# A change to a kernel

A Trainium2 kernel in raw Bass. Each change is traced through the code before it is run; then its result is given, and at the end why.

## The inputs

From the reference program:

~~~python
D_MODEL = 1024
BATCH = 1
SEQ = 512
DEPTH = 1
CHUNK = 64
N_MEM = 256
A_HEADS = 8
A_HEAD_DIM = 64
A_WIDTH = A_HEADS * A_HEAD_DIM
DECAY_LORA = 64
AAA_LORA = 64
GATE_LORA = 128
LNX_EPS = 64e-5
B_BLOCKS = 8
B_WIDTH = 512
B_BLOCK_DIM = B_WIDTH // B_BLOCKS
B_CONV = 4
LRU_C = 8.0
X_HEADS = 4
X_HEAD_DIM = D_MODEL // X_HEADS
D_FF = 2816
FFN_CONV = 3
NORM_EPS = 1e-6
RWKV_COLS = 3 * A_WIDTH + DECAY_LORA + AAA_LORA + GATE_LORA
P_IN = RWKV_COLS + 2 * B_WIDTH + 2 * D_MODEL
DEPTH_2 = 2
DEEPNORM_ALPHA = (2 * DEPTH_2) ** 0.25
DEEPNORM_BETA = (8 * DEPTH_2) ** -0.25
LN_EPS = 1e-5
RMS_EPS = 1e-6
NUM_BUCKETS = 32
REL_MAX_DIST = 2048
REL_HEADS = 4
GDN_HEADS = 6
GDN_DK = 128
GDN_DV = 128
GDN_CONV = 4
GDN_CHUNK = 64
GDN_QK = GDN_HEADS * GDN_DK
GDN_V = GDN_HEADS * GDN_DV
SWA_CONFIGS = ((128, 1), (512, 4), (2048, 16))
SWA_GROUPS = len(SWA_CONFIGS)
SWA_HEADS = 4
SWA_HEAD_DIM = 64
SWA_BLOCK = 128
SWA_QKV = SWA_GROUPS * SWA_HEADS * SWA_HEAD_DIM
DIFF_HEADS = 4
def setup_inputs(seed=0):
    out = dict(first_inputs(seed))
    for name, value in second_inputs(seed + 1).items():
        if name != "x":
            out[name + "_2"] = value
    return out
def setup_inputs(seed=0):
    import zlib
    import numpy as np
    out = dict(_drawn_inputs(seed))
    spreads = {}
    factors = {'k_k': 8.0,
     'k_a': 2.711,
     'lnx_g': 3.281,
     'lnx_b': 8.0,
     'conv_b_b': 3.028,
     'b_rg_a': 8.0,
     'b_rg_x': 8.0,
     'norm_x_g': 8.0,
     'norm_mem_g': 6.599,
     'ffn_conv_b': 4.787,
     'rel_bias_2': 4.539,
     'gdn_norm_w_2': 5.49,
     'diff_lambda_2': 8.0,
     'diff_norm_w_2': 6.988,
     'gla_w_gate_2': 3.25,
     'gla_b_gate_2': 8.0,
     'gla_norm_w_2': 7.445,
     'ffn_conv_b_2': 6.484}
    for name, (base, spread) in spreads.items():
        noise = np.random.default_rng([zlib.crc32(name.encode()), seed]).standard_normal(out[name].shape)
        drawn = base * np.exp(spread * noise) if base else spread * noise
        out[name] = jnp.asarray(drawn.astype(out[name].dtype))
    for name, factor in factors.items():
        out[name] = (out[name] * factor).astype(out[name].dtype)
    return out
~~~

## The kernel

This version passes the check below. Parts that the changes do not touch are left out, as marked.

~~~python
from contextlib import ExitStack, contextmanager
import math
import numpy as np
import concourse.bass as bass
from concourse import mybir
F32 = mybir.dt.float32
F32R = mybir.dt.float32r
ALU = mybir.AluOpType
ACT = mybir.ActivationFunctionType
AX_X = mybir.AxisListType.X
P = 128
S, D = 512, 1024
NT, ND = S // P, D // P
# ... lines 14 to 51 left out
    at = np.cumsum([0] + [len(x) for x in parts])
# ... lines 53 to 87 left out
    def at(self, name, kb, *shape, dtype=F32):
        STAGES[0] += 1
        return self.nc.alloc_sbuf_tensor_at(f"{name}_{STAGES[0]}", list(shape), dtype,
                                            offset=self.base + int(kb * 1024))
# ... lines 92 to 97 left out
class Weights:
# ... lines 99 to 106 left out
        self.source, self.order, self.after, self.unit, self.groups = [], {}, {}, {}, {}
# ... lines 108 to 134 left out
        self.after[name, n] = len(self.source)
# ... lines 136 to 143 left out
        self.after[name, g] = len(self.source)
# ... lines 145 to 173 left out
    def split_low(self, eng, end, on=None):
        while self.lows < min(len(self.source), end):
# ... lines 176 to 178 left out
            (on or self.nc.vector).tensor_tensor(self.low[c % SPLIT][:, 0:w], self.raw[c % RAW][:, 0:w],
                                                 self.high[c % SPLIT][:, 0:w].bitcast(F32),
                                                 ALU.subtract).then_inc(self.low_done, 1)
# ... lines 182 to 227 left out
    def sums_rows(self, pe, PS, name, g, tokens, high, low, after=None):
# ... lines 229 to 248 left out
class Fold:
    def __init__(self, nc, R, prefix, x, gain, high, low, sq, acc, rstd, var):
        self.nc, self.x, self.gain, self.high, self.low = nc, x, gain, high, low
        self.S = {n: R[prefix + n] for n in FOLD}
        self.sq, self.acc, self.rstd, self.var = sq, acc, rstd, var
    def act(self, act, k):
        self.nc.scalar.activation(self.high[:, k, :], self.x[:, k, :], ACT.Copy,
                                  scale=self.gain[:, k:k + 1]).then_inc(self.S["high_ok"], 1)
        if k >= 2:
            act.wait_ge(self.S["acc_ok"], k - 1)
        self.nc.scalar.activation(self.sq[k % 2][:], self.x[:, k, :], ACT.Square).then_inc(self.S["sq_ok"], 1)
    def dve(self, dve, k):
        dve.wait_ge(self.S["high_ok"], k + 1)
        self.nc.vector.scalar_tensor_tensor(self.low[:, k, :], self.x[:, k, :], self.gain[:, k:k + 1],
                                            self.high[:, k, :].bitcast(F32), ALU.mult,
                                            ALU.subtract).then_inc(self.S["low_ok"], 1)
    def pool(self, pool, k):
        pool.wait_ge(self.S["sq_ok"], k + 1)
# ... lines 267 to 272 left out
    def pe(self, pe, C):
        pe.wait_ge(self.S["acc_ok"], ND - 1)
        self.nc.tensor.matmul(self.var, C["over_d"][:], self.acc[:], start=True, stop=False)
        pe.wait_ge(self.S["sq_ok"], ND)
        self.nc.tensor.matmul(self.var, C["over_d"][:], self.sq[(ND - 1) % 2][:], start=False,
                              stop=True).then_inc(self.S["var_ok"], 1)
    def act_rstd(self, act, C):
        act.wait_ge(self.S["var_ok"], 1)
        self.nc.scalar.activation(self.rstd[:], self.var, ACT.Ln, bias=C["rms_eps"][:, 0:1]).then_inc(
            self.S["rstd_ok"], 1)
        act.wait_ge(self.S["rstd_ok"], 1)
        self.nc.scalar.activation(self.rstd[:], self.rstd[:], ACT.Exp, scale=-0.5).then_inc(self.S["rstd_ok"], 1)
FOLD = ("high_ok", "low_ok", "sq_ok", "acc_ok", "var_ok", "rstd_ok")
class LayerNorm:
    def __init__(self, nc, R, prefix, x, ready, gain, minus_gain, bias, high, low, arena, PS):
        self.nc, self.x, self.ready, self.gain, self.bias, self.high, self.low = nc, x, ready, gain, bias, high, low
        self.S = {n: R[prefix + n] for n in LN}
        self.minus_gain = minus_gain
# ... lines 291 to 307 stand in the diff
        self.nc.scalar.activation(self.sq[k % 2][:], self.x[:, k, :], ACT.Square).then_inc(self.S["sq_ok"], 1)
    def pool_half(self, pool):
        for k in range(2):
            self.ready(pool, k)
        self.nc.gpsimd.tensor_tensor(self.half[:], self.x[:, 0, :], self.x[:, 1, :], ALU.add).then_inc(
            self.S["half_ok"], 1)
        for k in (2, 3):
            self.ready(pool, k)
            pool.wait_ge(self.S["half_ok"], k - 1)
            self.nc.gpsimd.tensor_tensor(self.half[:], self.half[:], self.x[:, k, :], ALU.add).then_inc(
                self.S["half_ok"], 1)
    def pool(self, pool, k):
        gp = self.nc.gpsimd
        pool.wait_ge(self.S["zc_ok"], k + 1)
        if k == 0:
            gp.tensor_copy(self.sum[:], self.x[:, 0, :]).then_inc(self.S["sum_ok"], 1)
            pool.wait_ge(self.S["sq_ok"], 1)
            gp.tensor_copy(self.squares[:], self.sq[0][:]).then_inc(self.S["squares_ok"], 1)
        else:
            pool.wait_ge(self.S["sum_ok"], k)
            gp.tensor_tensor(self.sum[:], self.sum[:], self.x[:, k, :], ALU.add).then_inc(self.S["sum_ok"], 1)
            pool.wait_ge(self.S["sq_ok"], k + 1)
            pool.wait_ge(self.S["squares_ok"], k)
            gp.tensor_tensor(self.squares[:], self.squares[:], self.sq[k % 2][:], ALU.add).then_inc(
                self.S["squares_ok"], 1)
    def pe_centre(self, pe, C):
        pe.wait_ge(self.S["half_ok"], 3)
        self.nc.tensor.matmul(self.centre, C["over_half"][:], self.half[:], start=True, stop=True).then_inc(
            self.S["centre_ok"], 1)
# ... lines 337 to 347 stand in the diff
    def act_stats(self, act, C):
        act.wait_ge(self.S["e1_ok"], 1)
        self.nc.scalar.activation(self.mean2[:], self.e1, ACT.Square).then_inc(self.S["mean2_ok"], 1)
        act.wait_ge(self.S["var_ok"], 1)
        self.nc.scalar.activation(self.rstd[:], self.mean2[:], ACT.Ln, bias=C["ln_eps"][:, 0:1]).then_inc(
# ... lines 353 to 373 stand in the diff
        self.nc.scalar.activation(self.high[:, k, :], self.x[:, k, :], ACT.Identity,
                                  bias=self.bias[:, k:k + 1]).then_inc(self.S["high_ok"], 1)
    def dve_low(self, dve, k):
        dve.wait_ge(self.S["scaled"], k + 1)
        dve.wait_ge(self.S["high_ok"], k + 1)
# ... lines 379 to 390 stand in the diff
    sems = [nc.alloc_semaphore(f"{name}_{STAGES[0]}") for name in names]
    with nc.Block(no_gpsimd_drain=True) as block:
        yield block, dict(zip(names, sems, strict=True))
    nc.clear_and_free_semaphores(sems)
    nc.all_engine_barrier(sem_only=True)
def split_high(nc, act, src, high, k, done):
    nc.scalar.activation(high[:, k, :], src[:, k, :], ACT.Copy).then_inc(done, 1)
def split_low(nc, dve, src, high, low, k, high_done, done):
    dve.wait_ge(high_done, k + 1)
    nc.vector.tensor_tensor(low[:, k, :], src[:, k, :], high[:, k, :].bitcast(F32), ALU.subtract).then_inc(done, 1)
# ... lines 401 to 405 left out
def attention(nc, C, PS, items, width, values, loads=(), loaded=None):
    with stage(nc, "scores_ready", "logits_ready", "max_ready", "exp_ready", "probs_ready", "turned", "turned_sb",
               "pv_ready", "out_ready", "own") as (
            block, scores_ready, logits_ready, max_ready, exp_ready, probs_ready, turned, turned_sb, pv_ready,
            out_ready, own), Memory(nc) as mem:
# ... lines 411 to 460 left out
        def _(dve):
            steps = Steps(dve, own)
            def weigh(t):
# ... lines 464 to 468 left out
                if more:
# ... lines 470 to 473 left out
                    nc.vector.scalar_tensor_tensor(L[par][:, a:b], L[par][:, a:b], tot[:, par, 0:1], L[par][:, c:d],
                                                   ALU.mult, ALU.subtract).then_inc(probs_ready, 1)
# ... lines 476 to 478 left out
            for t in range(N + 1):
                if t < N:
# ... lines 481 to 484 left out
                    for i, (c, w, bank, pc, bias) in enumerate(it["logits"]):
                        dst, src = L[par][:, c:c + w], PS[2 * par + bank][:, pc:pc + w]
                        if bias is None:
                            ins = nc.vector.tensor_scalar(dst, src, it["scale"], None, ALU.mult)
                        else:
                            ins = nc.vector.scalar_tensor_tensor(dst, src, it["scale"], bias, ALU.mult, ALU.add)
# ... lines 491 to 505 left out
        def _(act):
            for t in range(N + 2):
                if t < N:
                    it, par = items[t], t % 2
                    act.wait_ge(max_ready, t + 1)
                    for i, (a, b) in enumerate(it["softmaxes"]):
                        ins = nc.scalar.activation(L[par][:, a:b], L[par][:, a:b], ACT.Exp, bias=nmax[:, par, i:i + 1],
# ... lines 513 to 535 left out
def causal_conv(nc, steps, dst, src, taps, bias, width):
    last = taps.shape[1] - 1
    steps.one(nc.vector.tensor_scalar(dst, src, taps[:, last:last + 1], bias, ALU.mult, ALU.add)
              if bias is not None else nc.vector.tensor_scalar(dst, src, taps[:, last:last + 1], None, ALU.mult))
# ... lines 540 to 545 left out
def gla_decays(nc, C, PS, GD, CU):
    with stage(nc, "projected", "act_done", "dve_done", "own_v", "own_a") as (
# ... lines 548 to 555 left out
        def _(act):
            steps = Steps(act, own_a)
            act.wait_ge(projected, 1)
            for n in range(2):
                steps(nc.scalar.activation(z[:, n, :], PS[n][:], ACT.Identity, bias=C["gla_b"][:, n:n + 1]))
# ... lines 561 to 566 left out
        def _(dve):
# ... lines 568 to 572 left out
            steps.one(nc.vector.tensor_tensor(z[:], z[:], e[:], ALU.subtract))
# ... lines 574 to 577 left out
def gla_chunk(nc, C, PS, Q, K, V, CU, ST, O, n):
# ... lines 579 to 581 left out
    with Memory(nc) as mem:
# ... lines 583 to 585 left out
        with stage(nc, "exponent", "expd", "own_v") as (block, exponent, expd, own_v):
            @block.vector
            def _(dve):
# ... lines 589 to 591 left out
                for i in range(subs):
                    m, w = n * P + i * GLA_SUB + GLA_SUB // 2 - 1, (i + 1) * GLA_SUB
                    mid = CU[:, :, m:m + 1]
                    steps(nc.vector.tensor_tensor(KH[:, i, :, 0:w], mid.broadcast_to([P, 2, w]), cu[:, :, 0:w],
                                                  ALU.subtract))
# ... lines 597 to 669 left out
def head_norm(nc, C, PS, O, heads, gain, factor=1.0, gate=None, turn=True):
    with stage(nc, "squared", "summed", "rstd_ok", "scaled", "own_v", "own_a") as (
# ... lines 672 to 675 left out
        def _(act):
# ... lines 677 to 687 left out
            steps(nc.scalar.activation(rs[:, heads - 1, :], PS[(heads - 1) % 4][:], ACT.Ln,
                                       bias=C["rms_eps"][:, 0:1]))
            steps.wait()
            for b in range(heads):
                nc.scalar.activation(rs[:, b, :], rs[:, b, :], ACT.Exp, scale=-0.5).then_inc(rstd_ok, 1)
# ... lines 693 to 700 left out
        def _(dve):
            steps = Steps(dve, own_v)
            for b in range(heads):
                dve.wait_ge(rstd_ok, b + 1)
                steps.one(nc.vector.tensor_scalar(rs[:, b, :], rs[:, b, :], gain[:, 0:1], factor, ALU.mult, ALU.mult))
                nc.vector.tensor_tensor(O[:, b, :], O[:, b, :], rs[:, b, :], ALU.mult).then_inc(scaled, 1)
            dve.wait_ge(scaled, heads)
# ... lines 708 to 728 left out
def mixer_region(nc, C, W, PS, A, E, x, constants, scratch, bias_row, rows_stored, gates, keep):
# ... lines 730 to 732 left out
    sq, acc, rstd = [E.at("sq", kb, P, S) for kb in (68, 70)], E.at("acc", 72, P, S), E.at("rstd", 74, P, S)
# ... lines 734 to 738 left out
    squares, norm = [E.at("k_square", kb, P, S) for kb in (82, 84)], [E.at("k_norm", kb, P, S) for kb in (86, 88)]
    scaled, gate = E.at("scaled", 98, P, S), [E.at("gate", kb, P, S) for kb in (90, 92, 94, 96)]
# ... lines 741 to 749 left out
    with region(nc, "gain", *(f"x{k}" for k in range(ND)), "constants", "filled", "raw_read", "conved", "gates", "ga",
# ... lines 751 to 755 left out
        def _(sp):
            sp.dma_start(table[0:32, :], A["rel_bias"]).then_inc(R["tables"], 16)
            sp.dma_start(hot[:], A["one_hot"]).then_inc(R["tables"], 16)
            sp.dma_start(C["norm_mix_g"][:], A["norm_mix_g"]).then_inc(R["gain"], 16)
# ... lines 760 to 771 left out
        def _(pe):
# ... lines 773 to 782 left out
            for i in range(4, len(blocks)):
                name, n = blocks[i]
                W.sums(pe, PS, name, [(n, 0)], high, low)
                if i in (5, 7, 9, 11):
# ... lines 787 to 790 left out
                    else:
                        pe.wait_ge(R["rstd_ok"], 1)
# ... lines 793 to 815 left out
        def _(act):
# ... lines 817 to 822 left out
            act.wait_ge(R["gain"], 16)
# ... lines 824 to 830 left out
            for i, (name, n) in enumerate(blocks):
# ... lines 832 to 836 left out
                if i < 2 * NB and i % 2 == 0:
                    nc.scalar.activation(p[:], p[:], ACT.Identity, bias=C["b_in"][:, n:n + 1]).then_inc(
                        R["raw_read"], 1)
                elif i < 2 * NB:
                    nc.scalar.activation(YB[:, i // 2, :], p[:], ACT.Gelu_apprx_tanh,
                                         bias=C["b_in"][:, n:n + 1]).then_inc(R["raw_read"], 1)
# ... lines 843 to 851 left out
                else:
# ... lines 853 to 856 left out
                    nc.scalar.activation(gate[m % 4][:], p[:], ACT.Sigmoid, bias=C["b_gates"][:, m:m + 1]).then_inc(
# ... lines 858 to 870 left out
                if i in (6, 8, 10, 12):
                    k = (i - 6) // 2
                    act.wait_ge(R["gates"], k + 1)
                    nc.scalar.activation(ga[:, k, :], PS[6][:], ACT.Sigmoid, bias=C["b_rg_a"][:, k:k + 1]).then_inc(
                        R["ga"], 1)
                    nc.scalar.activation(gx[:, k, :], PS[7][:], ACT.Sigmoid, bias=C["b_rg_x"][:, k:k + 1]).then_inc(
# ... lines 877 to 894 left out
                if i in (14, 16, 18, 20):
                    j = (i - 14) // 2
                    act.wait_ge(R["lora"], j + 1)
                    if j == 0:
                        act.wait_ge(R["low_ok"], ND)
                        act.wait_ge(R["sq_ok"], ND)
                    nc.scalar.activation(LD[:, j, :], PS[6][:], ACT.Sigmoid, bias=C["w0"][:, j:j + 1]).then_inc(
                        R["gated"], 1)
                    nc.scalar.activation(BV[:, j, :], PS[7][:], ACT.Sigmoid, bias=C["a0"][:, j:j + 1]).then_inc(
                        R["gated"], 1)
                if i in (19, 20, 22, 23):
# ... lines 906 to 909 left out
                    nc.scalar.activation(squares[j % 2][:], KN[:, j, :], ACT.Square).then_inc(R["squared"], 1)
                if 22 <= i < 22 + NA:
# ... lines 912 to 915 left out
                    nc.scalar.activation(norm[j % 2][:], PS[6 + j % 2][:], ACT.Sqrt).then_inc(R["k_norm"], 1)
            act.wait_ge(R["raw_read"], len(blocks))
        @block.vector
        def _(dve):
            steps = Steps(dve, R["own"])
# ... lines 921 to 925 left out
            dve.wait_ge(R["rstd_ok"], 2)
# ... lines 927 to 942 left out
            def lambdas_end():
# ... lines 944 to 946 left out
                nc.vector.tensor_tensor(lam8, lam8, col[:, 2, :], ALU.subtract).then_inc(R["lam_dve"], 1)
# ... lines 948 to 1051 left out
    _, at = one_hot_positions()
# ... lines 1053 to 1061 left out
def merge_region(nc, C, W, PS, A, E, x, gates, keep):
# ... lines 1063 to 1078 left out
    with region(nc, "mem_in", "x_in", "g_in", "a_in", "b_in", "squashed", "mean", "centred", "bonus", "valued", "y_sq",
# ... lines 1080 to 1082 left out
        norm = Fold(nc, R, "", x, C["norm_x_g"], x_high, x_low, x_sq, x_acc, x_rstd, PS[6][:])
# ... lines 1084 to 1091 left out
        def _(pe):
            def mean(j):
# ... lines 1094 to 1123 left out
                    nc.tensor.matmul(PS[6][:, 0:NMEM], C["over_d"][:], mem_acc[:], start=True, stop=False)
                    pe.wait_ge(R["mem_sq"], ND)
                    nc.tensor.matmul(PS[6][:, 0:NMEM], C["over_d"][:], mem_sq[(ND - 1) % 2][:], start=False,
                                     stop=True).then_inc(R["mem_var"], 1)
# ... lines 1128 to 1186 left out
        def _(act):
# ... lines 1188 to 1200 left out
            def log(j, bank):
                act.wait_ge(R["var"], j + 1)
                nc.scalar.activation(M[:, 4 + j, :], PS[bank][:], ACT.Ln, bias=C["lnx_eps"][:, 0:1]).then_inc(
# ... lines 1204 to 1214 left out
            for part in range(parts):
# ... lines 1216 to 1224 left out
                if part == 5:
                    act.wait_ge(R["mem_var"], 1)
                    nc.scalar.activation(mem_rstd[:], PS[6][:, 0:NMEM], ACT.Ln, bias=C["rms_eps"][:, 0:1]).then_inc(
# ... lines 1228 to 1279 left out
        def _(dve):
            steps = Steps(dve, R["own"])
            W.split_low(dve, c0 + SPLIT)
            for j in range(NA):
                dve.wait_ge(R["mean"], j + 1)
                nc.vector.tensor_tensor(Y[:, j, :], Y[:, j, :], PS[6 + j % 2][:], ALU.subtract).then_inc(
                    R["centred"], 1)
            for kk in range(ND):
                dve.wait_ge(R["mem_high"], kk + 1)
                nc.vector.scalar_tensor_tensor(mem_low[:, kk, :], mem[:, kk, :], C["norm_mem_g"][:, kk:kk + 1],
                                               mem_high[:, kk, :].bitcast(F32), ALU.mult, ALU.subtract).then_inc(
                    R["mem_low"], 1)
            def scaled(j):
# ... lines 1293 to 1301 left out
            def y_split(j):
                dve.wait_ge(R["y_high"], j + 1)
                nc.vector.tensor_tensor(y_low[:, j, :], Y[:, j, :], y_high[:, j, :].bitcast(F32),
                                        ALU.subtract).then_inc(R["y_low"], 1)
            for part in range(parts):
# ... lines 1307 to 1312 left out
                if part in (5, 6):
                    for j in (2 * part - 10, 2 * part - 9):
                        dve.wait_ge(R["yb_high"], j + 1)
                        nc.vector.tensor_tensor(b_low[:, j, :], YB[:, j, :], b_high[:, j, :].bitcast(F32),
                                                ALU.subtract).then_inc(R["yb_low"], 1)
# ... lines 1318 to 1326 left out
            for n in range(ND):
# ... lines 1328 to 1342 left out
                if n:
                    dve.wait_ge(R["m_high"], n)
                    nc.vector.tensor_tensor(low[:, n - 1, :], first[(n - 1) % 2][:], high[:, n - 1, :].bitcast(F32),
                                            ALU.subtract).then_inc(R["m_low"], 1)
# ... lines 1347 to 1350 left out
            nc.vector.tensor_tensor(low[:, ND - 1, :], first[(ND - 1) % 2][:], high[:, ND - 1, :].bitcast(F32),
                                    ALU.subtract).then_inc(R["m_low"], 1)
# ... lines 1353 to 1362 left out
            dve.wait_ge(R["rstd_ok"], 2)
# ... lines 1364 to 1380 left out
def first_recurrence_region(nc, C, PS, A, E, x, M, KN, BV, Y):
# ... lines 1382 to 1392 left out
    def at(n, g):
        return G * n + g + 1
# ... lines 1395 to 1404 left out
    with region(nc, "a_sums", "t_sums", "tt_sums", "w_ready", "t_ready", "tt_ready", "masked", "v_turned", "ab", "ak", "rk_scored",
# ... lines 1406 to 1725 left out
        def _(dve):
            def exponents(n):
# ... lines 1728 to 1733 left out
                nc.vector.tensor_tensor(X0[:], CU[:, :, t], mid, ALU.subtract).then_inc(R["sub"], 1)
                nc.vector.tensor_tensor(X5[:], CU[:, :, t], LD[:, :, t], ALU.subtract).then_inc(R["sub"], 1)
                dve.wait_ge(R["sub"], 4 * n + 2)
                nc.vector.tensor_tensor(LD[:, :, t], X0[:], LD[:, :, t], ALU.subtract).then_inc(R["sub"], 1)
                if n:
                    dve.wait_ge(R["b_turned"], n)
                nc.vector.tensor_tensor(X3[:], last, CU[:, :, t], ALU.subtract).then_inc(R["sub"], 1)
# ... lines 1741 to 1794 left out
            def rhs(n):
# ... lines 1796 to 1800 left out
                nc.vector.tensor_tensor(R_[:], RI[n % 2][:], PS[6][:], ALU.subtract).then_inc(R["r"], 1)
# ... lines 1802 to 1833 left out
            nc.vector.tensor_tensor(C["gd_low"][:], w_gd[:], C["gd_high"][:].bitcast(F32), ALU.subtract).then_inc(
                R["filled"], 1)
            nc.vector.tensor_tensor(C["ba_low"][:], w_ba[:], C["ba_high"][:].bitcast(F32), ALU.subtract).then_inc(
                R["filled"], 1)
            dve.wait_ge(R["lam_exp"], 1)
            nc.vector.tensor_tensor(C["lam"][:], e[:, 0:1], e[:, 1:2], ALU.subtract).then_inc(R["lam"], 1)
# ... lines 1840 to 1923 left out
def recurrence_region(nc, C, PS, E, QKVZ, BETA, GAM, O, keep):
# ... lines 1925 to 1938 left out
    def at(n, g):
        return G * n + g + 1
# ... lines 1941 to 1944 left out
    with region(nc, "a_sums", "t_sums", "tt_sums", "spread", "betas", "kk", "kq", "k_turned", "v_turned", "t_turned",
# ... lines 1946 to 2128 left out
        def _(act):
# ... lines 2130 to 2233 left out
            nc.scalar.activation(sums[:, :, done], sums[:, :, done], ACT.Ln, bias=C["rms_eps"][:, 0:1]).then_inc(R["log"], 1)
# ... lines 2235 to 2239 left out
            for g in range(G):
                act.wait_ge(R["head_sums"], at(n, g))
                nc.scalar.activation(of(2, n, g), wide(6 + g), ACT.Ln, bias=C["rms_eps"][:, 0:1]).then_inc(R["log"], 1)
            act.wait_ge(R["log"], 1)
            nc.scalar.activation(sums[:, :, done], sums[:, :, done], ACT.Exp, scale=-0.5).then_inc(R["rstd"], 1)
            act.wait_ge(R["log"], 3)
            nc.scalar.activation(sums[:, :, end], sums[:, :, end], ACT.Exp, scale=-0.5).then_inc(R["rstd"], 1)
        @block.vector
        def _(dve):
            def decays(n, g):
# ... lines 2250 to 2254 left out
                nc.vector.tensor_tensor(tail[:, n, a:b], wide(6 + g)[:, :, P - 1], col[:, n, a:b],
                                        ALU.subtract).then_inc(R["tail_sub"], 1)
# ... lines 2257 to 2311 left out
            def rhs(n, g):
# ... lines 2313 to 2317 left out
                nc.vector.tensor_tensor(R_[:, a:b, :], VR[n % 2][:, a:b, :], wide(6 + g), ALU.subtract).then_inc(R["r"], 1)
# ... lines 2319 to 2371 left out
            dve.wait_ge(R["rstd"], 1)
            dve.wait_ge(R["og"], at(n, 1))
            nc.vector.tensor_tensor(O[:, 0:H, done], O[:, 0:H, done], rs[:, :, done], ALU.mult).then_inc(R["final"], 1)
            dve.wait_ge(R["rstd"], 2)
            nc.vector.tensor_tensor(O[:, 0:H, end], O[:, 0:H, end], rs[:, :, end], ALU.mult).then_inc(R["final"], 1)
            dve.wait_ge(R["final"], 2)
# ... lines 2378 to 2421 left out
def residual_region(nc, C, W, PS, A, x, o, keep):
# ... lines 2423 to 2427 left out
    sq, acc, rstd = [A.at("sq", kb, P, S) for kb in (8, 10)], A.at("acc", 12, P, S), A.at("rstd", 14, P, S)
# ... lines 2429 to 2433 left out
    taps, bias = C["ffn_conv_w"], C["ffn_conv_b"]
    with region(nc, "o_high", "o_low", "gate_ready", "conved", "silu", "squared", "summed", "sum_read", "head_ln",
# ... lines 2436 to 2487 left out
        def _(act):
# ... lines 2489 to 2510 left out
            def head_rstd(a, b):
# ... lines 2512 to 2514 left out
                nc.scalar.activation(rs[:], rs[:], ACT.Ln, bias=C["rms_eps"][:, 0:1]).then_inc(R["head_ln"], 1)
# ... lines 2516 to 2546 left out
            nc.scalar.activation(z[:], z[:], ACT.Identity, bias=C["gdn_dt"][:, 0:1]).then_inc(R["gate_act"], 1)
# ... lines 2548 to 2581 left out
        def _(dve):
            steps = Steps(dve, R["own"])
# ... lines 2584 to 2590 left out
            def product_low(i):
                dve.wait_ge(R["f_high"], i + 1)
                nc.vector.tensor_tensor(FL[:, i, :], g[i % 2][:], FH[:, i, :].bitcast(F32),
                                        ALU.subtract).then_inc(R["f_low"], 1)
# ... lines 2595 to 2600 left out
            dve.wait_ge(R["rstd_ok"], 2)
            for i in range(NF):
                W.split_low(dve, W.ahead("ffn_in", 2 * i))
                W.wait(dve, "ffn_in", 2 * i)
                W.freed(nc.vector.tensor_tensor(raw[:], W.bank(PS, "ffn_in", 2 * i)[:], rstd[:], ALU.mult),
# ... lines 2606 to 2609 left out
                causal_conv(nc, steps, g[i % 2][:], raw[:], taps[:, i, :], bias[:, i:i + 1],
# ... lines 2611 to 2615 left out
                W.freed(nc.vector.tensor_tensor(val[:], W.bank(PS, "ffn_in", 2 * i + 1)[:], rstd[:], ALU.mult),
# ... lines 2617 to 2621 left out
            for n in range(ND):
                add_to_x("ffn_out", n)
# ... lines 2624 to 2652 left out
            for n in range(12):
# ... lines 2654 to 2677 left out
                if n >= 4:
                    k = n - 4
                    nc.vector.scalar_tensor_tensor(x[:, k, :], x[:, k, :], C["norm_final_g"][:, k:k + 1], rstd2[:],
                                                   ALU.mult, ALU.mult).then_inc(R["final"], 1)
            for gr in range(2):
                W.split_low(dve, W.ahead("swa_v", gr))
            dve.wait_ge(R["final"], ND)
# ... lines 2685 to 2691 left out
def layer_region(nc, C, W, PS, A, x, O, layer, odd=None, out=None):
    mixed, ffn_in, ffn_out = ("even_out", "odd_out")[layer], f"ffn_in_{layer}", f"ffn_out_{layer}"
# ... lines 2694 to 2697 left out
    taps, bias = C["ffn_conv_w2"][:, layer, :, :], C["ffn_conv_b2"][:, layer, :]
    with region(nc, "o_high", "o_low", "act_ready", "product", "f_high", "f_low", "own", "biases", "gd",
                "stored", *(f"a_{n}" for n in LN), *(f"b_{n}" for n in LN)) as (block, R):
        norm_a, norm_b = (
            LayerNorm(nc, R, prefix, x, lambda eng, k, name=name: W.evacuated(eng, name, k), C["ln_g"][:, i, :],
                      C["minus_g"][:, i, :], C["ln_b"][:, i, :], high, low, A, PS)
            for prefix, name, i in (("a_", mixed, 2 * layer), ("b_", ffn_out, 2 * layer + 1)))
        @block.sync
        def _(sp):
            W.load(sp, (W.end("gla_v") if odd else W.end(ffn_out)) + SPLIT + RAW)
            if out is not None:
                for k in range(ND):
                    sp.wait_ge(R["b_x_final"], k + 1)
# ... lines 2711 to 2713 left out
        def _(pe):
# ... lines 2715 to 2717 left out
            for i, group in enumerate(W.groups[mixed]):
                W.sums(pe, PS, mixed, group, high_o, low_o, R["o_low"] if i == 0 else None)
                if i == 2:
                    norm_a.pe_centre(pe, C)
            norm_a.pe_stats(pe, C)
            stream(ffn_in, 0, 1, R["a_low_ok"])
            stream(ffn_in, 1, None)
            for i, group in enumerate(W.groups[ffn_out]):
                W.sums(pe, PS, ffn_out, group, FH, FL, R["f_low"] if i < 5 else None)
                if i == 13:
                    norm_b.pe_centre(pe, C)
            norm_b.pe_stats(pe, C)
            if odd:
# ... lines 2731 to 2742 left out
        def _(act):
            W.split_high(act, W.first(mixed) + SPLIT)
            for k in range(8):
                split_high(nc, act, O, high_o, k, R["o_high"])
            def norm_in(norm, name):
                for n in range(ND):
                    W.split_high(act, W.ahead(name, n))
                    for k in range(5) if n == 4 else (n,) if n > 4 else ():
# ... lines 2751 to 2758 stand in the diff
                nc.scalar.activation(g[i % 2][:], g[i % 2][:], ACT.Silu).then_inc(R["act_ready"], 1)
                W.split_high(act, W.ahead(ffn_in, 2 * i + 1))
                act.wait_ge(R["product"], i + 1)
# ... lines 2762 to 2772 stand in the diff
                W.freed(nc.scalar.activation(odd["qk"][:, n, :], W.bank(PS, "diff_qk", n)[:], ACT.Copy), "diff_qk", n)
            def rows(name, dst):
                W.split_high(act, W.ahead(name, 0))
                W.wait(act, name, 0)
                for t in range(NT):
                    W.freed(nc.scalar.activation(dst[:, :, t, :], W.bank(PS, name, 0, t)[:].rearrange(
                        "p (n f) -> p n f", f=P), ACT.Copy), name, 0, t)
            rows("diff_v", odd["vd"])
            for n in range(8):
                W.split_high(act, W.ahead("gla_qkr", n))
                W.wait(act, "gla_qkr", n)
                W.freed(nc.scalar.activation(odd["QKR"][:, n, :], W.bank(PS, "gla_qkr", n)[:], ACT.Copy,
                                             scale=64 ** -0.5 if n < 2 else 1.0), "gla_qkr", n)
            rows("gla_v", odd["vg"])
            act.wait_ge(R["gd"], 1)
            nc.scalar.activation(odd["GD"][:], PS[6][0:16, :], ACT.Copy).then_inc(R["f_high"], 1)
# ... lines 2789 to 2793 left out
        def _(dve):
            steps = Steps(dve, R["own"])
            W.split_low(dve, W.first(mixed) + SPLIT)
            for k in range(8):
                split_low(nc, dve, O, high_o, low_o, k, R["o_high"], R["o_low"])
            def norm_in(norm, name):
                for n in range(ND):
                    W.split_low(dve, W.ahead(name, n))
                    W.wait(dve, name, n)
                    if name == ffn_out:
                        dve.wait_ge(R["a_x_final"], n + 1)
                    W.freed(nc.vector.scalar_tensor_tensor(x[:, n, :], x[:, n, :], ALPHA, W.bank(PS, name, n)[:],
# ... lines 2806 to 2819 stand in the diff
                                        ALU.subtract).then_inc(R["f_low"], 1)
            norm_in(norm_a, mixed)
            for i in range(NF):
                W.split_low(dve, W.ahead(ffn_in, 2 * i))
                W.wait(dve, ffn_in, 2 * i)
                if i >= 2:
                    dve.wait_ge(R["f_low"], i - 1)
                W.freed(causal_conv(nc, steps, g[i % 2][:], W.bank(PS, ffn_in, 2 * i)[:], taps[:, i, :],
                                    bias[:, i:i + 1], S), ffn_in, 2 * i)
# ... lines 2829 to 2832 left out
                W.freed(causal_conv(nc, steps, val[:], W.bank(PS, ffn_in, 2 * i + 1)[:], taps[:, NF + i, :],
                                    bias[:, NF + i:NF + i + 1], S), ffn_in, 2 * i + 1)
# ... lines 2835 to 2838 left out
            norm_in(norm_b, ffn_out)
            if odd:
                for n in range(8):
                    W.split_low(dve, W.ahead("diff_qk", n))
                W.split_low(dve, W.ahead("diff_v", 0))
                for n in range(8):
                    W.split_low(dve, W.ahead("gla_qkr", n))
                W.split_low(dve, W.ahead("gla_v", 0))
# ... lines 2847 to 2861 stand in the diff
    ("ck", [(0, 4, 2), (4, 4, 2)], "rows"), ("cv", [(0, 4, 2), (4, 4, 2)], "rows"),
    (["branch_a", "branch_b"], {n: [(b, 0) for b in range(8)] for n in ("branch_a", "branch_b")}),
    ("mix_out", trios(range(8))), ("cq", trios(range(8))),
    ("co", trios(range(8))), ("ffn_in", trios(range(2 * NF))), ("ffn_out", deep_blocks()),
    ("gdn_in", trios(range(24))), ("swa_qk", ONE(12)), ("swa_v", [(0, 2, NT), (2, 4, NT)], "rows"),
    ("even_out", trios(range(8))), ("ffn_in_0", trios(range(2 * NF))), ("ffn_out_0", deep_blocks()),
    ("diff_qk", trios(range(8))), ("diff_v", [(0, 4, NT)], "rows"), ("gla_qkr", ONE(8)),
    ("gla_v", [(0, 4, NT)], "rows"),
    ("odd_out", trios(range(8))), ("ffn_in_1", trios(range(2 * NF))), ("ffn_out_1", deep_blocks()),
]
CONSTANTS = [
    ("ident", (P, P)), ("over_d", (P, P)), ("pair_ones", (P, P)), ("pair_mean", (P, P)), ("mean_head", (P, P)),
# ... lines 2874 to 2887 left out
def build(nc, A, out, scratch):
    with Memory(nc) as keep, ExitStack() as banks:
# ... lines 2890 to 2892 left out
        C, constants = {}, []
# ... lines 2894 to 2932 left out
        TZ = E.at("full_bias", 66, P, SWA_HEADS, TZ_W)
        near, far = bias_cuts(scratch, G0, G12, TZ)
        residual_region(nc, C, W, PS, E, x, o, {
            "rows_stored": rows_stored, "biases": (near[0::3], near[1::3] + near[2::3]), "BETA": BETA, "GAM": GAM,
            "qk": qk, "vs": vs, "QKVZ": QKVZ, "rstd": E.at("rstd_last", 14, P, S),
# ... lines 2938 to 2964 left out
        layer_region(nc, C, W, PS, E, x, OE, 0, odd={
            "qk": qk, "vd": vd, "QKR": QKR, "vg": vg, "GD": GD, "biases": far})
        with E.above(82), Memory(nc) as m2:
            items = []
            for hd in range(4):
                for t in range(NT):
                    w = (t + 1) * P
                    bias = TZ[:, hd, 384 - t * P:384 - t * P + w]
                    items.append({
                        "scores": [(c, 0, qk[64 * c:64 * c + 64, hd, chunk(t)],
                                    qk[64 * c:64 * c + 64, 4 + hd, 0:w], True, True) for c in range(2)],
                        "logits": [(c * w, w, c, 0, bias) for c in range(2)], "scale": 64 ** -0.5,
# ... lines 2977 to 2992 left out
        layer_region(nc, C, W, PS, E, x, OD, 1, out=out)
# ... lines 2994 to 3013 left out
def shape_constants():
# ... lines 3015 to 3023 left out
    return {
        "ident": np.eye(P, dtype=f), "over_d": np.full((P, P), 1.0 / D, f), "pair_ones": same64,
# ... lines 3026 to 3031 left out
def kernel(**inputs):
    import concourse.bacc as _bacc
    from concourse.bass_utils import run_bass_kernel_spmd as _run
    I = {k: np.asarray(v) for k, v in inputs.items()}
    w_in, b_in = I["w_in"][0], I["b_in"][0]
    even, odd = I["w_in_even_2"][0], I["w_in_odd_2"][0]
    g = 2 * GDN_HEADS
    a = shape_constants()
    a.update({
# ... lines 3041 to 3046 left out
        "ffn_in": tiled(paired(I["w_ffn_in"][0])), "ffn_out": tiled(I["w_ffn_out"][0]),
# ... lines 3048 to 3050 left out
        "diff_qk": tiled(odd[:, 0:1024]), "diff_v": tiled(odd[:, 1024:1536]),
        "gla_qkr": tiled(np.concatenate([odd[:, 1536:2048], odd[:, 2560:3072]], axis=1)),
        "gla_v": tiled(odd[:, 2048:2560]), "w_gd": rows_of(odd[:, 3072:]), "odd_out": tiled(I["w_out_odd_2"][0]),
# ... lines 3054 to 3077 left out
    for name, v in a.items():
        arrays[f"in_{name}_dram"] = np.ascontiguousarray(v)
        A[name] = nc.dram_tensor(f"in_{name}_dram", v.shape, F32, kind="ExternalInput").ap()
# ... lines 3081 to 3086 left out
~~~

## The check

Each version is built for the chip and then run in the instruction-level simulator with its race detector on. The run must end, and the outputs must be finite and agree with the reference within bounds. A version can fail by a data race, a semaphore race, a deadlock, NaN or inf, wrong values, a read of memory that it has not written, or a refusal by the build. The simulator fills memory that was never written with NaN and refuses most reads of bytes that still belong to an earlier tile. The race detector takes semaphore waits and drains, with what follows from them, as order. Queue order serves between TensorE's matmuls and transposes, except in the row-tile case below; on another engine it does not order a compute instruction's write after an earlier compute instruction's read, whatever the distance. It also counts as data races, when nothing orders them, two engines on one PSUM bank and 32-partition quadrant, reads included; two matmuls from different row tiles of one tiling mode into one bank and quadrant; and two Pool instructions in which different Q7 cores both read or both write the same 16 partitions, the cores being counted from each operand's start partition. A wait on an engine's compute instruction covers its earlier compute instructions. Most reads of SBUF or PSUM bytes last written under another tensor's name are refused, padding included.

## Change 1, to the kernel above

~~~diff
--- before.py
+++ after.py
@@ -291,17 +291,20 @@
         a = arena
         self.sq = [a.at("ln_sq", 8, P, 512), a.at("ln_sq", 10, P, 512)]
         self.sum, self.squares = a.at("ln_sum", 12, P, 512), a.at("ln_squares", 14, P, 512)
-        self.rstd, self.mean = a.at("ln_rstd", 0, P, 512), a.at("ln_mean", 2, P, 512)
+        self.rstd = a.at("ln_rstd", 0, P, 512)
         self.half, self.mean2 = a.at("ln_half", 4, P, 512), a.at("ln_mean2", 6, P, 512)
         self.centre, self.e1, self.e2 = PS[6][:], PS[7][:], PS[6][:]
     def dve_centre(self, dve, n):
         for k in range(5) if n == 4 else (n,) if n > 4 else ():
             if k == 0:
-                dve.wait_ge(self.S["centre_ok"], 1)
+                dve.wait_ge(self.S["centre_sb"], 1)
             self.ready(dve, k)
-            self.nc.vector.tensor_tensor(self.x[:, k, :], self.x[:, k, :], self.centre,
+            self.nc.vector.tensor_tensor(self.x[:, k, :], self.x[:, k, :], self.half[:],
                                          ALU.subtract).then_inc(self.S["zc_ok"], 1)
     def act(self, act, k):
+        if k == 0:
+            act.wait_ge(self.S["centre_ok"], 1)
+            self.nc.scalar.activation(self.half[:], self.centre, ACT.Copy).then_inc(self.S["centre_sb"], 1)
         act.wait_ge(self.S["zc_ok"], k + 1)
         if k >= 2:
             act.wait_ge(self.S["squares_ok"], k - 1)
@@ -337,11 +340,12 @@
     def pe_stats(self, pe, C):
         pe.wait_ge(self.S["sum_ok"], ND - 1)
         self.nc.tensor.matmul(self.e1, C["over_d"][:], self.sum[:], start=True, stop=False)
+        pe.wait_ge(self.S["centre_sb"], 1)
+        pe.wait_ge(self.S["squares_ok"], ND - 1)
+        self.nc.tensor.matmul(self.e2, C["over_d"][:], self.squares[:], start=True, stop=False)
         pe.wait_ge(self.S["zc_ok"], ND)
         self.nc.tensor.matmul(self.e1, C["over_d"][:], self.x[:, ND - 1, :], start=False, stop=True).then_inc(
             self.S["e1_ok"], 1)
-        pe.wait_ge(self.S["squares_ok"], ND - 1)
-        self.nc.tensor.matmul(self.e2, C["over_d"][:], self.squares[:], start=True, stop=False)
         pe.wait_ge(self.S["sq_ok"], ND)
         self.nc.tensor.matmul(self.e2, C["over_d"][:], self.sq[(ND - 1) % 2][:], start=False, stop=True).then_inc(
             self.S["e2_ok"], 1)
@@ -353,21 +357,24 @@
             self.S["rstd_ok"], 1)
         act.wait_ge(self.S["rstd_ok"], 1)
         self.nc.scalar.activation(self.rstd[:], self.rstd[:], ACT.Exp, scale=-0.5).then_inc(self.S["rstd_ok"], 1)
+    def dve_mean(self, dve, k):
+        dve.wait_ge(self.S["sq_ok"], k + 1)
+        self.nc.vector.tensor_tensor(self.x[:, k, :], self.x[:, k, :], self.e1, ALU.subtract).then_inc(
+            self.S["mean_off"], 1)
     def dve_stats(self, dve):
+        dve.wait_ge(self.S["e1_ok"], 1)
+        dve.wait_ge(self.S["mean2_ok"], 1)
+        self.dve_mean(dve, 0)
         dve.wait_ge(self.S["e2_ok"], 1)
-        dve.wait_ge(self.S["mean2_ok"], 1)
         self.nc.vector.tensor_tensor(self.mean2[:], self.e2, self.mean2[:], ALU.subtract).then_inc(
             self.S["var_ok"], 1)
+        for k in range(1, 4):
+            self.dve_mean(dve, k)
         dve.wait_ge(self.S["rstd_ok"], 2)
-        self.nc.vector.tensor_tensor(self.mean[:], self.e1, self.rstd[:], ALU.mult).then_inc(self.S["mean_ok"], 1)
     def dve_scale(self, dve, k):
-        v, x = self.nc.vector, self.x[:, k, :]
-        v.scalar_tensor_tensor(x, x, self.gain[:, k:k + 1], self.rstd[:], ALU.mult, ALU.mult).then_inc(
-            self.S["own"], 1)
-        if k == 0:
-            dve.wait_ge(self.S["mean_ok"], 1)
-        dve.wait_ge(self.S["own"], k + 1)
-        v.scalar_tensor_tensor(x, self.mean[:], self.minus_gain[:, k:k + 1], x, ALU.mult, ALU.add).then_inc(
+        x = self.x[:, k, :]
+        dve.wait_ge(self.S["mean_off"], k + 1)
+        self.nc.vector.scalar_tensor_tensor(x, x, self.gain[:, k:k + 1], self.rstd[:], ALU.mult, ALU.mult).then_inc(
             self.S["scaled"], 1)
     def act_high(self, act, k):
         act.wait_ge(self.S["scaled"], k + 1)
@@ -379,12 +386,38 @@
         self.nc.vector.scalar_tensor_tensor(self.low[:, k, :], self.x[:, k, :], self.bias[:, k:k + 1],
                                             self.high[:, k, :].bitcast(F32), ALU.add,
                                             ALU.subtract).then_inc(self.S["low_ok"], 1)
-    def pool_final(self, pool, k):
-        pool.wait_ge(self.S["low_ok"], k + 1)
-        self.nc.gpsimd.tensor_scalar(self.x[:, k, :], self.x[:, k, :], self.bias[:, k:k + 1], None,
-                                     ALU.add).then_inc(self.S["x_final"], 1)
-LN = ("half_ok", "centre_ok", "zc_ok", "sq_ok", "sum_ok", "squares_ok", "e1_ok", "e2_ok", "mean2_ok", "var_ok",
-      "rstd_ok", "mean_ok", "own", "scaled", "high_ok", "low_ok", "x_final")
+    def act_final(self, act, k):
+        self.nc.scalar.activation(self.x[:, k, :], self.x[:, k, :], ACT.Identity,
+                                  bias=self.bias[:, k:k + 1]).then_inc(self.S["x_final"], 1)
+    def dve_split(self, dve):
+        for k in range(4):
+            self.dve_scale(dve, k)
+            self.dve_mean(dve, k + 4)
+            self.dve_low(dve, k)
+        self.dve_scale(dve, 4)
+        for k in range(5, ND):
+            self.dve_scale(dve, k)
+            self.dve_low(dve, k - 1)
+        self.dve_low(dve, ND - 1)
+    def dve_last(self, dve):
+        for k in range(4):
+            self.dve_scale(dve, k)
+            self.dve_mean(dve, k + 4)
+        for k in range(4, ND):
+            self.dve_scale(dve, k)
+    def act_split(self, act):
+        for k in range(ND + 2):
+            if k < ND:
+                self.act_high(act, k)
+            if k >= 2:
+                act.wait_ge(self.S["low_ok"], k - 1)
+                self.act_final(act, k - 2)
+    def act_last(self, act):
+        for k in range(ND):
+            act.wait_ge(self.S["scaled"], k + 1)
+            self.act_final(act, k)
+LN = ("half_ok", "centre_ok", "centre_sb", "zc_ok", "sq_ok", "sum_ok", "squares_ok", "e1_ok", "e2_ok", "mean2_ok", "var_ok",
+      "rstd_ok", "mean_off", "scaled", "high_ok", "low_ok", "x_final")
 @contextmanager
 def region(nc, *names):
     STAGES[0] += 1
@@ -2751,8 +2784,7 @@
                         norm.act(act, k)
                 norm.act_stats(act, C)
             norm_in(norm_a, mixed)
-            for k in range(ND):
-                norm_a.act_high(act, k)
+            norm_a.act_split(act)
             for i in range(NF):
                 W.split_high(act, W.ahead(ffn_in, 2 * i))
                 W.evacuated(act, ffn_in, 2 * i)
@@ -2762,11 +2794,11 @@
                 nc.scalar.activation(FH[:, i, :], g[i % 2][:], ACT.Copy).then_inc(R["f_high"], 1)
             norm_in(norm_b, ffn_out)
             if not odd:
+                norm_b.act_last(act)
                 return
             for dst, src in odd["biases"]:
                 act.dma_start(dst, src).then_inc(R["biases"], 16)
-            for k in range(ND):
-                norm_b.act_high(act, k)
+            norm_b.act_split(act)
             for n in range(8):
                 W.split_high(act, W.ahead("diff_qk", n))
                 W.wait(act, "diff_qk", n)
@@ -2806,14 +2838,10 @@
                                                            ALU.mult, ALU.add), name, n)
                     norm.dve_centre(dve, n)
                 norm.dve_stats(dve)
-                for k in range(ND):
-                    norm.dve_scale(dve, k)
-                    if name == ffn_out and not odd:
-                        dve.wait_ge(R["b_scaled"], k + 1)
-                        nc.vector.tensor_scalar(x[:, k, :], x[:, k, :], norm.bias[:, k:k + 1], None,
-                                                ALU.add).then_inc(R["b_x_final"], 1)
-                    else:
-                        norm.dve_low(dve, k)
+                if name == ffn_out and not odd:
+                    norm.dve_last(dve)
+                else:
+                    norm.dve_split(dve)
             def product_low(i):
                 dve.wait_ge(R["f_high"], i + 1)
                 nc.vector.tensor_tensor(FL[:, i, :], g[i % 2][:], FH[:, i, :].bitcast(F32),
@@ -2847,15 +2875,12 @@
                 dve.wait_ge(R["b_x_final"], ND)
         @block.gpsimd
         def _(pool):
-            def norm_in(norm, final):
+            def norm_in(norm):
                 norm.pool_half(pool)
                 for k in range(ND - 1):
                     norm.pool(pool, k)
-                if final:
-                    for k in range(ND):
-                        norm.pool_final(pool, k)
-            norm_in(norm_a, True)
-            norm_in(norm_b, bool(odd))
+            norm_in(norm_a)
+            norm_in(norm_b)
 ONE = lambda blocks: [[(n, 0)] for n in range(blocks)]
 PROJECTIONS = [
     ("mix_in", trios(MIX_ORDER)), ("mix_gate_a", ONE(8)), ("mix_gate_b", ONE(8)),
~~~

### Trace

1. Hunks in order.
- `__init__`: `self.mean` (arena 2 KiB) goes.
- `dve_centre`: waits `centre_sb`, subtracts SBUF `half` instead of PS[6].
- `act`, k == 0: new ACT copy PS[6] to `half`, increments `centre_sb`.
- `pe_stats`: the first `e2` matmul (PS[6]) moves before the closing `e1` matmul (PS[7]), with a wait on `centre_sb`.
- `dve_mean`: subtracts `e1` from x[k], increments `mean_off`; `dve_stats` and `dve_scale` are rewritten.
- `pool_final` goes; `act_final`, `dve_split`, `dve_last`, `act_split`, `act_last` arrive; in `LN`, `mean_ok` and `own` become `centre_sb` and `mean_off`.
- `layer_region`: ACT, DVE and Pool calls follow.

2. Reuse of `half`. Pool writes it with `half_ok` reaching 3. PE does `pe.wait_ge(self.S["half_ok"], 3)`, reads it and increments `centre_ok`. ACT waits `centre_ok` 1 before overwriting, so both Pool's accesses and PE's read precede the write. DVE reads `half` after `centre_sb` 1. The tensor is F32 [P, 512] and is written under its own name before each read. Does norm_b's Pool write of the same bytes race with norm_a's DVE reads? `pool_half` starts with `self.ready(pool, 0)`, which is `W.evacuated` of `ffn_out`, an event that follows a DVE instruction issued after all of norm_a's subtractions. A wait on that instruction covers the earlier ones. Closed.

3. Could the new path DVE -> ACT -> PE deadlock? On DVE, n = 0..3 evacuate without centring; at n = 4, after evacuating block 4, DVE blocks on `centre_sb`. ACT reaches k = 0 at n = 4 too, after `W.split_high(act, W.ahead(name, 4))`. DVE has already run its own `split_low` through that same point and freed blocks 0 to 4. Formerly DVE stopped there for `centre_ok` and ACT stopped there for `zc_ok`, which itself required `centre_ok`. PE therefore must finish the centre matmul with the same splits and freed banks in hand as before. The only new need is that ACT reach n = 4, and PE's centre already needed the splits ACT makes up to there or less. The body of `split_high` is left out; no added wait feeds back into it.

4. PS[6]. The centre is now read only by ACT. PE writes `e2` into PS[6] after `pe.wait_ge(self.S["centre_sb"], 1)`, so that read is complete. DVE reads `e2` only after `e2_ok`. `e1` is still open in PS[7] when `e2` starts; the Trainium skill's PSUM page limits what a first matmul clears to its own 2 KiB bank, so the open sum survives.
Is the moved `squares_ok` 7 wait circular? Pool at k = 6 needs `zc_ok` 7, `sq_ok` 7 and its own counters; ACT at k = 7 needs `squares_ok` 6. None needs `e1_ok`. It closes.

5. PS[7] has new readers. ACT reads `e1` for Square and increments `mean2_ok`. DVE waits `e1_ok` 1 and `mean2_ok` 1 before `dve_mean(0)`, so ACT and DVE do not meet on that bank. PE meanwhile may write only PS[6].
The last DVE read of `e1` is now `dve_mean(7)`, in trip k = 3 of `dve_split`, after `low_ok` may have reached 3. Could PE's next stream already write bank 7? `stream(ffn_in, 0, 1, R["a_low_ok"])` may begin accumulation at `low_ok` 1. The bank map of `W.bank` is left out. Printed evidence: `pe_centre` writes PS[6] after group 2 of the trios while blocks 5 to 7 still await evacuation, and `e1` opens in PS[7] during that tail; trios fit a six-bank ring, 0 to 5. `mixer_region` also uses PS[6] and PS[7] beside streamed blocks. The copy of `GD` from PS[6] in the odd tail fits too. No printed line puts a streamed block in bank 7; this remains the residual risk.

6. Does `dve_mean(k)` overwrite x[k] under a reader? Its readers are ACT's Square, Pool's sum, PE's `e1` matmul and the half sum. For k = 0 DVE waits `sq_ok` 1, and for k = 7 `sq_ok` 8, covering Square. Pool sums x[0] to x[6]; PE waited `sum_ok` 7 before `e1`, and DVE waited `e1_ok`, so those reads come first. x[7] is read by the closing `e1` matmul itself, which increments `e1_ok`. The half sum precedes `centre_ok`. The engine's own read after write is also ordered: ACT's Square waited on `zc_ok` k+1 before it gave `sq_ok`.

7. Stats values. `dve_stats` waits `mean2_ok`, later `e2_ok`, then writes mean2 = e2 - mean2, `var_ok` 1. ACT waits `var_ok`, runs Ln then Exp, `rstd_ok` 2, waited on before the first scale. (x - e1) * gain * rstd equals the old x*gain*rstd - gain*mean*rstd algebraically. Every x[k] loses `e1` exactly once: 0; 1, 2, 3; then 4 to 7 through k + 4.

8. `dve_split` by hand, against `act_split`.
- k = 0: scale 0 needs `mean_off` 1, gives `scaled` 1; mean 4; low 0 needs `high_ok` 1, which ACT's trip 0 gives.
- k = 2: low 2 needs `high_ok` 3; ACT's trip 2 issues `act_high(2)` before waiting `low_ok` 1, so no cycle.
- Scale 4 needs `mean_off` 5; eight have been issued by then. Scale 5, then low 4 needs `high_ok` 5; ACT trip 4 comes after final 1, which needs `low_ok` 2, already given.
- Last: low 7 needs `high_ok` 8, from ACT trip 7, whose predecessor final 4 needs `low_ok` 5. Trips 8 and 9 wait `low_ok` 7 and 8. All satisfied.
All increments of each of these semaphores come from one engine.

9. ACT's in-place write of x[k-2] after its own read in `act_high(k-2)`: queue order would not serve. The chain does: `high_ok` k-1, then `dve.wait_ge(self.S["high_ok"], k + 1)` in `dve_low`, then `low_ok` k-1, then ACT's wait. DVE's low read is covered by the same wait. The low value uses x before the bias and adds bias itself, so writing x afterwards keeps it right.

10. `dve_last` and `act_last`. `mean_off` again covers scale k; ACT waits `scaled` k+1 and adds bias in place. The sync engine waits `b_x_final` k+1 before its store. ACT now runs `act_last` before its `return`, so the eight increments exist. DVE never waits on ACT inside `dve_last`.

11. Removed blocks. Consumers of `x_final` remain: `dve.wait_ge(R["a_x_final"], n + 1)` before the `ffn_out` evacuation and `dve.wait_ge(R["b_x_final"], ND)` at the end; ACT supplies 8 for each norm. For norm_a, ACT finishes the finals before the FFN, needing only DVE lows. `Steps(dve, R["own"])` uses the region's own `"own"`, still listed. `norm_in(norm_a)` on Pool matches the new signature.

12. Operand rules: each new DVE subtraction has at most one PSUM input; ACT reads PSUM and writes fp32 SBUF; SBUF operands start at partition 0. Legal. The semaphore count is unchanged.

13. Weighing. No printed line yields a fault. The riskiest access is `dve_mean`'s overwrite of x[k] and its late read of PS[7]; `dve.wait_ge(self.S["e1_ok"], 1)` closes the first, and the second rests on streamed blocks keeping off bank 7, which the printed tail of the mixed blocks supports. The forecast is that it passes; were it to fail, a bank conflict on PS[7] would be the likeliest.

Verdict before the run: it passes the check (chance of passing: 86 in 100).

### Result

The version passed the check. It also gave the right result on a Trainium2 chip.

## Why change 1 passed

A near version failed with a data race:

~~~text
PsumBankConflict: PSUM bank conflict (core 0): DVE READ(bank6) and the earlier PE WRITE(bank6) both use PSUM bank 6, partitions 0-31, and nothing orders them: the earlier instruction is PE instruction #6855 and engine DVE is only synchronized with PE instructions through #6853.
Prior Instruction I-15524 :  PE Matmult wait:S[a_squares_ok_267]>=7 out=[dt.float32@bank6_set:[[512, 128], [1, 512]]] in=[dt.float32@ln_squares_271_15063_set:[[512, 128], [1, 512]], dt.float32@over_d_14_set:[[128, 128], [1, 128]]] start_tensor_calc=True stop_tensor_calc=False tile_size=(128, 128) tile_position=(0, 0) 
[cut]
~~~

From that version to this one:

~~~diff
--- before.py
+++ after.py
@@ -298,9 +298,12 @@
         for k in range(5) if n == 4 else (n,) if n > 4 else ():
             if k == 0:
-                dve.wait_ge(self.S["centre_ok"], 1)
+                dve.wait_ge(self.S["centre_sb"], 1)
             self.ready(dve, k)
-            self.nc.vector.tensor_tensor(self.x[:, k, :], self.x[:, k, :], self.centre,
+            self.nc.vector.tensor_tensor(self.x[:, k, :], self.x[:, k, :], self.half[:],
                                          ALU.subtract).then_inc(self.S["zc_ok"], 1)
     def act(self, act, k):
+        if k == 0:
+            act.wait_ge(self.S["centre_ok"], 1)
+            self.nc.scalar.activation(self.half[:], self.centre, ACT.Copy).then_inc(self.S["centre_sb"], 1)
         act.wait_ge(self.S["zc_ok"], k + 1)
         if k >= 2:
@@ -338,5 +341,5 @@
         pe.wait_ge(self.S["sum_ok"], ND - 1)
         self.nc.tensor.matmul(self.e1, C["over_d"][:], self.sum[:], start=True, stop=False)
-        pe.wait_ge(self.S["zc_ok"], 5)
+        pe.wait_ge(self.S["centre_sb"], 1)
         pe.wait_ge(self.S["squares_ok"], ND - 1)
         self.nc.tensor.matmul(self.e2, C["over_d"][:], self.squares[:], start=True, stop=False)
@@ -414,5 +417,5 @@
             act.wait_ge(self.S["scaled"], k + 1)
             self.act_final(act, k)
-LN = ("half_ok", "centre_ok", "zc_ok", "sq_ok", "sum_ok", "squares_ok", "e1_ok", "e2_ok", "mean2_ok", "var_ok",
+LN = ("half_ok", "centre_ok", "centre_sb", "zc_ok", "sq_ok", "sum_ok", "squares_ok", "e1_ok", "e2_ok", "mean2_ok", "var_ok",
       "rstd_ok", "mean_off", "scaled", "high_ok", "low_ok", "x_final")
 @contextmanager
~~~

The weakest place is the early first `e2` matmul into PS[6], the bank that holds the centre. In the near version DVE subtracted `self.centre` from all eight blocks, and in `pe_stats` PE waited only `sum_ok` 7, `zc_ok` 5 and `squares_ok` 7 before the first `e2` matmul. Pool's seventh square sum follows `pool.wait_ge(self.S["zc_ok"], k + 1)` with k = 6, so these waits cover seven centre reads and leave the one for k = 7 free.

The message fits. The PE write waits `a_squares_ok_267` >= 7, takes `ln_squares`, and starts a sum in bank 6. DVE's read there is ordered only through PE #6853, not #6855. The part of the message shown here does not print the DVE instruction. DVE's only other read of `PS[6]` in the norm follows `e2_ok`, and the first seven centre reads are ordered, which leaves the subtraction for k = 7.

Here DVE subtracts `self.half[:]`. ACT alone reads the centre, and `pe.wait_ge(self.S["centre_sb"], 1)` puts that read before the write. DVE next reads the bank after `e2_ok`. The deciding rule, one bank and quadrant for one engine at a time, is in the message and on the Trainium skill's PSUM page. The earlier passing kernel started `e2` only after `zc_ok` reached `ND`.

The trace in hindsight. The forecast was right. Step 4 decided it: the centre has one reader, ACT, and PE waits `centre_sb` before `e2`; its count of `squares_ok` also holds.

Step 10 is false in "DVE never waits on ACT inside `dve_last`": its four `dve_mean` calls wait `sq_ok` 5 to 8, which ACT increments. These are already met, since DVE passed `e2_ok`, and PE's closing `e2` matmul waits `sq_ok` 8.

Step 13 overstates `e1_ok` as what closes the overwrite of x[k]: the closing `e1` matmul does not wait for ACT's Square of x[7], which `sq_ok` 8 covers, as step 6 says.

Step 5 rested on left-out lines: "trios fit a six-bank ring" is a guess about `W.bank`. The clean run settles for the simulator that DVE's late read of PS[7] meets no unordered streamed matmul; the chip run gave the right result.

To carry over. When an accumulation is started earlier in a PSUM bank that still holds another value, count every read of that value against the waits, including those implied through other engines. Seven of eight covered is still a conflict, and one copy to SBUF with a wait on it covers the bank.
